# A change to a kernel

A Trainium2 kernel in Tile. Each change is traced through the code before it is run; then its result is given, and at the end why.

## The inputs

From the reference program:

~~~python
D_MODEL = 1024
BATCH = 1
SEQ = 4096
DEPTH = 1
ATTN_WIDTH = D_MODEL // 2
HGRN_WIDTH = D_MODEL - ATTN_WIDTH
MIX_WIDTH = ATTN_WIDTH + HGRN_WIDTH
ATTN_HEAD_DIM = 64
ATTN_HEADS = ATTN_WIDTH // ATTN_HEAD_DIM
HGRN_EXPAND = 128
HGRN_HEADS = HGRN_WIDTH // HGRN_EXPAND
DILATED_PATTERNS = ((128, 1), (512, 4), (2048, 16))
ATTN_BLOCK = 128
ROPE_THETA = 500000.0
ROPE_DIMS = ATTN_HEAD_DIM // 4
HGRN_CHUNK = 64
NORM_EPS = 1e-6
IN_COLS = 4 * ATTN_WIDTH + 4 * HGRN_WIDTH
kernel_name = "hymba_dilated_attn_hgrn2_hybrid"
_first_inputs = setup_inputs
_narrow_inputs = setup_inputs
_drawn_inputs = setup_inputs
def setup_inputs(seed: int = 0) -> dict:
    key = jax.random.key(seed)
    ks = jax.random.split(key, 10)
    x = jax.random.normal(ks[0], (BATCH, SEQ, D_MODEL), jnp.float32)
    offset = jax.random.randint(ks[1], (BATCH, 1), 0, 4096, dtype=jnp.int32)
    positions = (offset + jnp.arange(SEQ, dtype=jnp.int32)[None, :]).astype(jnp.int32)
    w_in = jax.random.normal(ks[2], (DEPTH, D_MODEL, IN_COLS), jnp.float32) * D_MODEL ** -0.5
    w_out = jax.random.normal(ks[3], (DEPTH, MIX_WIDTH, D_MODEL), jnp.float32) * MIX_WIDTH ** -0.5
    mix_norm_w = 1.0 + 0.02 * jax.random.normal(ks[4], (DEPTH, D_MODEL), jnp.float32)
    attn_out_norm_w = 1.0 + 0.02 * jax.random.normal(ks[5], (DEPTH, ATTN_WIDTH), jnp.float32)
    hgrn_out_norm_w = 1.0 + 0.02 * jax.random.normal(ks[6], (DEPTH, HGRN_WIDTH), jnp.float32)
    hgrn_lb_raw = 0.1 * jax.random.normal(ks[7], (DEPTH + 1, HGRN_WIDTH), jnp.float32)
    final_norm_w = 1.0 + 0.02 * jax.random.normal(ks[8], (D_MODEL,), jnp.float32)
    return {"x": x, "positions": positions, "w_in": w_in, "w_out": w_out,
            "mix_norm_w": mix_norm_w, "attn_out_norm_w": attn_out_norm_w,
            "hgrn_out_norm_w": hgrn_out_norm_w, "hgrn_lb_raw": hgrn_lb_raw,
            "final_norm_w": final_norm_w}
def setup_inputs(seed=0):
    import zlib
    import numpy as np
    out = dict(_first_inputs(seed))
    spreads = {}
    factors = {}
    for name, (base, spread) in spreads.items():
        noise = np.random.default_rng([zlib.crc32(name.encode()), seed]).standard_normal(out[name].shape)
        drawn = base * np.exp(spread * noise) if base else spread * noise
        out[name] = __import__('jax').numpy.asarray(drawn.astype(out[name].dtype))
    for name, factor in factors.items():
        out[name] = (out[name] * factor).astype(out[name].dtype)
    return out
def setup_inputs(seed=0):
    out = dict(_narrow_inputs(seed))
    wider = {'mix_norm_w': 3.6,
     'attn_out_norm_w': 8.65,
     'hgrn_out_norm_w': 8.59,
     'hgrn_lb_raw': 12.0,
     'final_norm_w': 3.37}
    for name, times in wider.items():
        mean = out[name].mean()
        out[name] = (mean + times * (out[name] - mean)).astype(out[name].dtype)
    return out
def setup_inputs(seed=0):
    import zlib
    import numpy as np
    out = dict(_drawn_inputs(seed))
    spreads = {}
    factors = {}
    for name, (base, spread) in spreads.items():
        noise = np.random.default_rng([zlib.crc32(name.encode()), seed]).standard_normal(out[name].shape)
        drawn = base * np.exp(spread * noise) if base else spread * noise
        out[name] = __import__('jax').numpy.asarray(drawn.astype(out[name].dtype))
    for name, factor in factors.items():
        out[name] = (out[name] * factor).astype(out[name].dtype)
    return out
~~~

## The kernel

This version passes the check below.

~~~python
from contextlib import ExitStack
import numpy as np
import concourse.bacc as bacc
import concourse.bass as bass
import concourse.tile as tile
from concourse import mybir
from concourse._compat import with_exitstack
from concourse.bass_utils import run_bass_kernel_spmd
F32 = mybir.dt.float32
F32R = mybir.dt.float32r
I32 = mybir.dt.int32
U8 = mybir.dt.uint8
AF = mybir.ActivationFunctionType
ALU = mybir.AluOpType
AX = mybir.AxisListType
PSUM = bass.MemoryType.PSUM
DRAM = bass.MemoryType.DRAM
S = 4096
D = 1024
NB = 32
KT = 8
NH = 8
EPS = 1e-6
NEG = -1e30
TWO_PI = 6.283185307179586
C1 = 6.28125
C2 = float(np.float32(1.9353071795e-03))
C3 = TWO_PI - C1 - C2
MAGIC = 12582912.0
BIG = 1.0e19
ORDER = ["A0", "A1", "A2", "A3", "H0", "H1", "H2", "H3"]
def cols(t, r, d, j, n, p=slice(None)):
    return t[p].rearrange("p (g r u) -> p r g u", r=d, u=8)[:, r, 16 * j : 16 * (j + n)]
@with_exitstack
def layer(ctx: ExitStack, tc: tile.TileContext, x, xT, xP, pos, w_in, w_out, nw, anw, hnw, lbraw, fnw,
          ident_in, mask_in, trih_in, invf_in, out):
    nc = tc.nc
    V, A, G, T = nc.vector, nc.scalar, nc.gpsimd, nc.tensor
    dma = nc.sync.dma_start
    const = ctx.enter_context(tc.tile_pool(name="const", bufs=1))
    dram = ctx.enter_context(tc.tile_pool(name="scratch", bufs=1, space=DRAM))
    qk_d = [dram.tile([128, 4, S], F32, name=f"qk_d{p}") for p in range(4)]
    v_d = [dram.tile([S, 2, 128], F32, name=f"v_d{p}") for p in range(4)]
    xh_d = [dram.tile([4, 128, 1024], F32, name=f"xh_d{t}") for t in range(NB // 2)]
    sg_d = dram.tile([S, 512], F32, name="sg_d")
    y_d = dram.tile([S, D], F32, name="y_d")
    ml_d = dram.tile([NH, 2, 2, S], F32, name="ml_d")
    omlb_d = dram.tile([1, 512], F32, name="omlb_d")
    rstd_d = dram.tile([1, S], F32, name="rstd_d")
    ident = const.tile([128, 128], F32, name="ident")
    mask = const.tile([128, 3, 256], F32, name="mask")
    caus = const.tile([128, 128], U8, name="caus")
    nwt = const.tile([128, KT], F32, name="nwt")
    nnwt = const.tile([128, KT], F32, name="nnwt")
    mid = ExitStack()
    wp = mid.enter_context(tc.tile_pool(name="wp", bufs=8))
    xp = mid.enter_context(tc.tile_pool(name="xp", bufs=2))
    one = ExitStack()
    p1p = one.enter_context(tc.tile_pool(name="p1p", bufs=2))
    ssq = p1p.tile([128, NB], F32, name="ssq", bufs=1)
    rstd = p1p.tile([128, NB], F32, name="rstd", bufs=1)
    rcos = p1p.tile([128, NB, 16], F32, name="rcos", bufs=1)
    rsin = p1p.tile([128, NB, 16], F32, name="rsin", bufs=1)
    rstdn = const.tile([128, NB], F32, name="rstdn")
    dma(nwt, nw)
    V.tensor_scalar(nnwt, nwt, -1.0, None, op0=ALU.mult)
    def rotary_tables():
        su = p1p.tile([128, 2, 512], F32, name="C", bufs=3).rearrange("p g c -> p (g c)")
        ang, kk, wrap = (su[:, 256 * i : 256 * (i + 1)].rearrange("p (b e) -> p b e", e=8) for i in range(3))
        pf, inv, pt = su[:, 768 : 768 + NB], su[:, 800:808], su[:, 832 : 832 + NB].bitcast(I32)
        dma(pt, pos)
        dma(inv, invf_in)
        V.tensor_copy(pf, pt)
        V.tensor_tensor(ang, pf.unsqueeze(2).to_broadcast([128, NB, 8]), inv.unsqueeze(1).to_broadcast([128, NB, 8]),
                        op=ALU.mult)
        V.tensor_scalar(kk, ang, 1.0 / TWO_PI, MAGIC, op0=ALU.mult, op1=ALU.add)
        V.tensor_scalar(kk, kk, MAGIC, None, op0=ALU.subtract)
        for c in (C1, C2, C3):
            V.scalar_tensor_tensor(ang, kk, -c, ang, op0=ALU.mult, op1=ALU.add)
        lim = 3.1415925
        V.tensor_scalar(kk, ang, TWO_PI / 4, None, op0=ALU.add)
        V.tensor_scalar(wrap, kk, TWO_PI / 2, -TWO_PI, op0=ALU.is_gt, op1=ALU.mult)
        V.tensor_tensor(kk, kk, wrap, op=ALU.add)
        for t in (ang, kk):
            V.tensor_scalar(t, t, lim, -lim, op0=ALU.min, op1=ALU.max)
        A.activation(rsin[:, :, 8:16], ang, AF.Sin)
        V.tensor_scalar(rsin[:, :, 0:8], rsin[:, :, 8:16], -1.0, None, op0=ALU.mult)
        for n in range(2):
            A.activation(rcos[:, :, 8 * n : 8 * n + 8], kk, AF.Sin)
    def constants():
        trih = p1p.tile([128, 128], F32, name="trih", tag="gvA", bufs=1)
        for t, src in ((ident, ident_in), (mask, mask_in), (trih, trih_in)):
            dma(t, src)
        V.tensor_scalar(caus, trih, 0.0, None, op0=ALU.is_gt)
    def lower_bounds():
        lb = p1p.tile([4, 2, 128], F32, name="lb", tag="sg")
        mx = p1p.tile([4, 128], F32, name="lbm", bufs=1)
        dma(lb, lbraw.rearrange("t (h e) -> h t e", h=4))
        V.tensor_max(mx, lb[:, 0], lb[:, 1])
        for t in range(2):
            V.tensor_sub(lb[:, t], lb[:, t], mx)
        A.activation(lb, lb, AF.Exp)
        V.tensor_add(mx, lb[:, 0], lb[:, 1])
        V.reciprocal(mx, mx)
        V.tensor_mul(mx, mx, lb[:, 1])
        dma(omlb_d.rearrange("o (h e) -> (o h) e", h=4), mx)
    def rsqrt(pool, u, n, scale, eps, tag):
        m = pool.tile([128, n], F32, name=tag + "m")
        V.tensor_scalar(m, u, scale, eps, op0=ALU.mult, op1=ALU.add)
        r = pool.tile([128, n], F32, name=tag + "r")
        A.activation(r, m, AF.Ln)
        A.activation(r, r, AF.Exp, scale=-0.5)
        q = pool.tile([128, n], F32, name=tag + "q")
        V.tensor_mul(q, r, r)
        V.tensor_mul(q, q, m)
        V.tensor_scalar(q, q, -0.5, 1.5, op0=ALU.mult, op1=ALU.add)
        V.tensor_mul(r, r, q)
        return r
    def after(i, j):
        tc.add_manual_dep(i.ins, j.ins.name, mybir.DependencyInfo(mybir.DependencyClass.NoSync, mybir.DependencyReason.DATA),
                          reason="order of accumulation groups in a bank")
    def fetch_w(g, k, rp, tag, bufs):
        raw = rp.tile([128, 512], F32, name=tag, bufs=bufs)
        dma(raw, w_in[g, k])
        return raw
    def load_w(g, raws=()):
        for k in range(KT):
            raw = raws[k] if k < len(raws) else fetch_w(g, k, xp, "raw", 3)
            hi = wp.tile([128, 512], F32R, name="whi", bufs=8)
            lo = wp.tile([128, 512], F32R, name="wlo", bufs=8)
            for c, s in ((slice(0, 128), nnwt), (slice(128, 512), nwt)):
                A.activation(hi[:, c], raw[:, c], AF.Copy, scale=s[:, k : k + 1])
                V.scalar_tensor_tensor(lo[:, c], raw[:, c], s[:, k : k + 1], hi[:, c].bitcast(F32),
                                       op0=ALU.mult, op1=ALU.subtract)
            yield hi, lo
    def split_tile(src, lo_eng, pool, tag, bufs):
        t = pool.tile([128, 1024], F32R, name=tag, bufs=bufs)
        hi, lo = t[:, 0:512], t[:, 512:1024]
        A.activation(hi, src, AF.Copy)
        lo_eng.tensor_tensor(lo, src, hi.bitcast(F32), op=ALU.subtract)
        return t
    def parts(t):
        return t[:, 0:512], t[:, 512:1024]
    def project(X, W):
        ps = ps_t.tile([128, 512], F32, name="att")
        for k in range(KT):
            hi, lo = X[k // 4]
            c = slice((k % 4) * 128, (k % 4 + 1) * 128)
            whi, wlo = W[k]
            T.matmul(ps, hi[:, c], whi, start=(k == 0), stop=False)
            T.matmul(ps, hi[:, c], wlo, start=False, stop=False)
            T.matmul(ps, lo[:, c], whi, start=False, stop=(k == KT - 1))
        return ps
    def load_pair(t, g):
        res = []
        with tc.high_priority():
            for q in range(4):
                if g == 4:
                    raw = xp.tile([128, 512], F32, name="raw", bufs=3)
                    dma(raw, xP[t, :, q * 512 : (q + 1) * 512])
                    xs = split_tile(raw, G, xp, "xs", 5)
                    dma(xh_d[t][q], xs.bitcast(F32))
                else:
                    xs = xp.tile([128, 1024], F32R, name="xs", bufs=5)
                    dma(xs.bitcast(F32), xh_d[t][q])
                res.append(parts(xs))
        return res
    def accumulate(groups):
        first = None
        for k in range(KT):
            for g, (o, pairs) in enumerate(groups):
                for n, (l, r) in enumerate(pairs(k)):
                    m = T.matmul(o, l, r, start=first is None, stop=(k == KT - 1 and g == len(groups) - 1 and n == 2))
                    if first is None:
                        first = m
                    elif k == 0 and n == 0:
                        after(m, first)
    def project_T(X, W):
        ps = ps_p.tile([128, 512], F32, name="proj")
        def pairs(c):
            def f(k):
                xs = slice(k % 2 * 256, k % 2 * 256 + 256)
                (xh, xl), (wh, wl) = X[k // 2], W[k]
                return (wh[:, c], xh[:, xs]), (wh[:, c], xl[:, xs]), (wl[:, c], xh[:, xs])
            return f
        accumulate([(ps[:, 256 * n : 256 * (n + 1)], pairs(slice(128 * n, 128 * (n + 1)))) for n in range(2)])
        return ps
    def project_N(X, W):
        ps = ps_p.tile([128, 512], F32, name="proj")
        def pairs(n):
            def f(k):
                a = k % 2 * 256 + n * 128
                xs, c = slice(a, a + 128), slice(256, 512)
                (xh, xl), (wh, wl) = X[k // 2], W[k]
                return (xh[:, xs], wh[:, c]), (xh[:, xs], wl[:, c]), (xl[:, xs], wh[:, c])
            return f
        accumulate([(ps[:, 256 * n : 256 * (n + 1)], pairs(n)) for n in range(2)])
        return ps
    def row_stats(t):
        s2 = p1p.tile([128, 2, 2], F32, name="s2")
        for i in range(2):
            for h in range(2):
                xr = xp.tile([128, 512], F32, name="raw", bufs=3)
                dma(xr, x[(2 * t + i) * 128 : (2 * t + i + 1) * 128, h * 512 : (h + 1) * 512])
                A.activation(xr, xr, AF.Square, accum_out=s2[:, i, h : h + 1])
        V.tensor_add(ssq[:, 2 * t : 2 * t + 2], s2[:, :, 0], s2[:, :, 1])
        r = rsqrt(p1p, ssq[:, 2 * t : 2 * t + 2], 2, 1.0 / D, EPS, "rs")
        V.tensor_copy(rstd[:, 2 * t : 2 * t + 2], r)
    def sigm(e):
        V.tensor_scalar(e, e, BIG, 1.0, op0=ALU.min, op1=ALU.add)
        A.activation(e, e, AF.Ln)
        A.activation(e, e, AF.Exp, scale=-1.0)
    def attn_rows(P, b, C, gv):
        bs = slice(b * 128, (b + 1) * 128)
        t2 = p1p.tile([128, 2, 4, 16], F32, name="rot")
        c = C[:, :, 0:256].rearrange("p g (q e) -> p g q e", q=4)
        for n in range(2):
            sn = rsin[:, b : b + 1, 8 * n : 8 * n + 8].unsqueeze(1).to_broadcast([128, 2, 4, 8])
            V.tensor_mul(t2[:, :, :, 8 * n : 8 * n + 8], c[:, :, :, 8 - 8 * n : 16 - 8 * n], sn)
        c16 = c[:, :, :, 0:16]
        V.tensor_mul(c16, c16, rcos[:, b : b + 1, :].unsqueeze(1).to_broadcast([128, 2, 4, 16]))
        V.tensor_add(c16, c16, t2)
        hl = p1p.tile([128, 2, 2, 128], F32R, name="hl")
        rv = C[:, :, 256:384].rearrange("p g (q e) -> p g q e", q=2)
        V.tensor_copy(hl[:, :, :, 0:64], rv)
        G.tensor_tensor(hl[:, :, :, 64:128], rv, hl[:, :, :, 0:64].bitcast(F32), op=ALU.subtract)
        for g in range(2):
            dma(v_d[2 * P + g][bs], hl[:, g].bitcast(F32))
        pt_ = ps_x.tile([128, 512], F32, name="tr")
        for g in range(2):
            for q in range(2):
                T.transpose(pt_[:, g * 256 + q * 128 : g * 256 + (q + 1) * 128], C[:, g, q * 128 : (q + 1) * 128], ident)
        st = p1p.tile([128, 2, 4, 128], F32R, name="stk")
        p4 = pt_.rearrange("p (g n c) -> p g n c", g=2, n=2)
        A.activation(st[:, :, 0:2], p4, AF.Copy)
        V.tensor_sub(st[:, :, 2:4], p4, st[:, :, 0:2].bitcast(F32))
        for g in range(2):
            dma(qk_d[2 * P + g][:, :, bs], st[:, g].bitcast(F32))
        e = p1p.tile([128, 2, 128], F32, name="sg")
        A.activation(e, C[:, :, 384:512], AF.Exp, scale=-1.0)
        sigm(e)
        V.tensor_mul(e, e, C[:, :, 384:512])
        V.tensor_mul(e, e, gv)
        dma(sg_d[bs, P * 256 : (P + 1) * 256], e.rearrange("p g c -> p (g c)"))
    hst = {}
    def load_vec(pool, p):
        c = slice(p * 128, (p + 1) * 128)
        v0 = pool.tile([128, 128], F32, name="gv0H", bufs=1)
        dma(v0, hnw[:, c].partition_broadcast(128))
        v1 = pool.tile([128, 2], F32, name="gv1", bufs=2)
        dma(v1[:, 0:1], omlb_d[:, c].rearrange("o c -> c o"))
        V.tensor_scalar(v1[:, 1:2], v1[:, 0:1], -1.0, None, op0=ALU.mult)
        return v0, v1
    def hgrn_gates(t, ps):
        omlb, nomlb = hvec[1][:, 0:1], hvec[1][:, 1:2]
        rb = hp.tile([128, 256], F32, name="hrb", bufs=1)
        dma(rb, rstd_d[:, t * 256 : (t + 1) * 256].partition_broadcast(128))
        z = hp.tile([128, 2, 256], F32, name="hz", bufs=1)
        e = hp.tile([128, 2, 256], F32, name="he", bufs=1)
        V.tensor_tensor(z, ps.rearrange("p (a c) -> p a c", a=2), rb.unsqueeze(1).to_broadcast([128, 2, 256]), op=ALU.mult)
        A.activation(e, z, AF.Exp, scale=-1.0)
        sigm(e)
        G.tensor_tensor(z[:, 1], z[:, 1], e[:, 1], op=ALU.mult)
        cum = hp.tile([128, 256], F32, name="hcum", bufs=1)
        A.activation(cum, e[:, 0], AF.Ln, scale=nomlb, bias=1.0)
        V.tensor_tensor_scan(cum, keep, cum, 0.0, op0=ALU.mult, op1=ALU.add)
        c2 = cum.rearrange("p (n c) -> p n c", n=2)
        V.scalar_tensor_tensor(c2, c2[:, :, 127:128].to_broadcast([128, 2, 128]), -0.5, c2, op0=ALU.mult, op1=ALU.add)
        ea = hp.tile([128, 256], F32, name="hea", bufs=2)
        A.activation(ea, cum, AF.Exp)
        A.activation(cum, cum, AF.Exp, scale=-1.0)
        qd = hp.tile([128, 256], F32, name="hqd", bufs=2)
        G.tensor_tensor(qd, z[:, 1], ea, op=ALU.mult)
        kd = hp.tile([128, 256], F32, name="hkd", bufs=2)
        V.scalar_tensor_tensor(kd, e[:, 0], omlb, cum, op0=ALU.mult, op1=ALU.mult)
        return qd, kd, ea
    def hgrn_values(t, ps):
        n0 = 2 * t % 4
        if n0 == 0:
            hst["gv"] = hp.tile([128, 4, 256], F32, name="hgv", bufs=2)
            hst["ss"] = hp.tile([128, 4], F32, name="hss", bufs=2)
        gv = hst["gv"][:, n0 : n0 + 2]
        for n in range(2):
            b = 2 * t + n
            A.activation(gv[:, n], ps[:, 256 * n : 256 * (n + 1)], AF.Copy, scale=rstdn[:, b : b + 1])
        e = hp.tile([128, 2, 128], F32, name="heg", bufs=1)
        A.activation(e, gv[:, :, 0:128], AF.Exp, scale=-1.0)
        sigm(e)
        G.tensor_tensor(gv[:, :, 0:128], gv[:, :, 0:128], e, op=ALU.mult)
        G.tensor_tensor(gv[:, :, 0:128], gv[:, :, 0:128], hvec[0].unsqueeze(1).to_broadcast([128, 2, 128]), op=ALU.mult)
    def hgrn_block(hh, b, qd, kd, g):
        st = hst
        vo = st["gv"][:, b % 4, 128:256]
        p = ps_h.tile([128, 512], F32, name=f"hp{b % 2 + 1}")
        T.transpose(p[:, 0:128], kd, ident)
        k = hp.tile([128, 128], F32, name="hk", bufs=2)
        A.activation(k, p[:, 0:128], AF.Copy)
        T.matmul(p[0:64, 0:128], kd[:, 0:64], qd, start=True, stop=True)
        T.matmul(p[64:128, 64:128], kd[:, 64:128], qd[:, 64:128], start=True, stop=True)
        att = atts[b % 2]
        V.copy_predicated(att, caus, p[:, 0:128])
        kv = T.matmul(p[:, 128:256], k, vo, start=True, stop=True)
        po = p[:, 256:384]
        o1 = T.matmul(po, att, vo, start=True, stop=(b == 0))
        after(o1, kv)
        if b > 0:
            sp = hp.tile([128, 128], F32, name="hs", bufs=2)
            V.tensor_scalar(sp, st["R"], st["g"], g, op0=ALU.mult, op1=ALU.mult)
            T.matmul(po, qd, sp, start=False, stop=True)
        R = hp.tile([128, 128], F32, name="hR", bufs=2)
        if b > 0:
            V.tensor_add(R, p[:, 128:256], sp)
        else:
            V.tensor_copy(R, p[:, 128:256])
        st["R"], st["g"] = R, g
        A.activation(vo, po, AF.Copy)
        A.activation(p[:, 384:512], vo, AF.Square, accum_out=st["ss"][:, b % 4 : b % 4 + 1])
        if b % 4 == 3:
            r = rsqrt(hp, st["ss"], 4, 1.0 / 128, EPS, "hr")
            gv = st["gv"]
            for i in range(4):
                V.scalar_tensor_tensor(gv[:, i, 128:256], gv[:, i, 128:256], r[:, i : i + 1], gv[:, i, 0:128],
                                       op0=ALU.mult, op1=ALU.mult)
            b0 = b - 3
            yv = y_d[b0 * 128 : (b0 + 4) * 128, 512 + hh * 128 : 512 + (hh + 1) * 128].rearrange("(i r u) c -> i u r c", r=16, u=8)
            for i in range(4):
                dma(yv[i], gv[:, i, 128:256])
    def load_qk(h, c0, n):
        cs = slice(c0, c0 + n)
        qk = qk_d[h // 2][64 * (h % 2) : 64 * (h % 2) + 64]
        for t, u0, u1 in ((KH, 1, 1), (KL, 3, 3), (QS, 0, 2)):
            dma(t[0:64, cs].bitcast(F32), qk[:, u0, cs])
            dma(t[64:128, cs].bitcast(F32), qk[:, u1, cs])
    def queries(d, r, j0):
        if d == 1:
            return QS[:, 128 * j0 : 128 * (j0 + 4)]
        q = tp.tile([128, 512], F32R, name="qc", bufs=2)
        if d == 16:
            v = QS.rearrange("p (g r u) -> p r g u", r=16, u=8)[:, r : r + 2]
            G.tensor_copy(q.rearrange("p (r g u) -> p r g u", r=2, u=8), v)
        else:
            G.tensor_copy(q.rearrange("p (g u) -> p g u", u=8), cols(QS, r, d, j0, 4))
        return q
    def score(h, d, r, j0, q, ml, loc):
        ps = ps_t.tile([128, 512], F32, name="att")
        pt = tp.tile([128, 512], F32, name="pt", bufs=5)
        off = 0
        parts = []
        for j in (j0, j0 + 1):
            nk = 2 if j else 1
            o = ps[:, off : off + 128 * nk]
            ks = (r, d, j - nk + 1, nk)
            T.matmul(o, q[:, j % 2 * 128 : (j % 2 + 1) * 128], cols(KH, *ks), start=True, stop=False)
            T.matmul(o, q[:, j % 2 * 128 : (j % 2 + 1) * 128], cols(KL, *ks), start=False, stop=True)
            parts.append((j, nk, o, off))
            off += 128 * nk
        for j, nk, o, off in parts:
            if d == 1:
                m, l = ml[:, 0, j, 2:3], ml[:, 1, j, 2:3]
            else:
                c = j * d + r
                m, l = ml[:, 0, c : c + 1], ml[:, 1, c : c + 1]
            p_ = pt[:, off : off + 128 * nk]
            V.tensor_tensor_reduce(out=p_, in0=o, in1=mask[:, (1, 4, 16).index(d), 256 - 128 * nk : 256], scale=-0.125, scalar=3e38,
                                   op0=ALU.add, op1=ALU.min, accum_out=m)
            A.activation(p_, p_, AF.Exp, scale=-1.0, bias=m, accum_out=l)
            for k in range(nk):
                loc[(j - nk + 1 + k, j)] = pt[:, off + 128 * k : off + 128 * (k + 1)]
    def flip(d, j0, nb, loc):
        units = [(k, q) for k in (j0, j0 + 1) for q in (k, k + 1) if q < nb]
        w = 128 * len(units)
        ps = ps_t.tile([128, 512], F32, name="att")
        for n, u in enumerate(units):
            T.transpose(ps[:, n * 128 : (n + 1) * 128], loc[u], ident)
        ph = tp.tile([128, 512], F32R, name="ph", bufs=4)
        pl = tp.tile([128, 512], F32R, name="pl", bufs=4)
        A.activation(ph[:, :w], ps[:, :w], AF.Copy)
        V.tensor_sub(pl[:, :w], ps[:, :w], ph[:, :w].bitcast(F32))
        return {u: (ph, pl, n * 128) for n, u in enumerate(units)}
    def weigh(seq, out):
        po = ps_o.tile([128, 512], F32, name="po")
        steps = [(v, pp[:, o : o + 128 * n], c, n) for (v, (ph, pl, o), c, n) in seq for pp in (ph, pl)]
        for s, (v, rh, c, n) in enumerate(steps):
            T.matmul(po[:, 128 * c : 128 * (c + n)], v, rh, start=(s == 0), stop=(s == len(steps) - 1))
        return po
    def other(po, o, c=slice(0, 512)):
        t = tp.tile([128, 512], F32, name="pot", bufs=2)
        A.activation(t[o : o + 64, c], po[64 - o : 128 - o, c], AF.Copy)
        return t[o : o + 64, c]
    def exchange(h, di, ml, nat):
        d = (16, 4)[di]
        md = ml_d[h, di]
        ps = ps_t.tile([64, 128], F32, name="att")
        T.transpose(ps, ml.rearrange("i q c -> i (q c)"), ident)
        mt = tp.tile([64, 128], F32, name="mt", tag="mr", bufs=1)
        V.tensor_copy(mt, ps)
        for q in range(2):
            if d == 16:
                mv = md[q].rearrange("(j g r u) -> j r g u", g=16, r=d, u=8)
                for j in range(2):
                    dma(mv[j], mt[32 * q + 16 * j : 32 * q + 16 * (j + 1)].rearrange("r (g u) -> r g u", u=8))
            else:
                mv = md[q].rearrange("(j g r u) -> r j g u", g=16, r=d, u=8)
                for r in range(d):
                    dma(mv[r], mt[32 * q + r : 32 * (q + 1) : d].rearrange("j (g u) -> j g u", u=8))
        mr = tp.tile([32, 2, 128], F32, name="mr", tag="mr", bufs=1)
        dma(mr, md.rearrange("q (b i) -> b q i", i=128))
        return mr
    def arrive(di, mr, nat):
        ps = ps_t.tile([128, 2, 32], F32, name="att")
        for q in range(2):
            T.transpose(ps[:, q], mr[:, q], ident[0:32, 0:32])
        V.tensor_copy(nat[:, :, :, di], ps)
    def head(h):
        p, i = h // 2, h % 2
        nat = tp.tile([128, 2, NB, 3], F32, name="nat", bufs=2)
        pend = []
        for di, d in enumerate((16, 4, 1)):
            nb = NB // d
            sv = v_d[p].rearrange("(j g r u) q c -> r j g u q c", g=16, r=d, u=8)
            ml = nat if d == 1 else tp.tile([128, 2, NB], F32, name="ml", bufs=1)
            loc = {}
            ready = []
            for r in range(d):
                loc[r] = {}
                for j in range(0, nb, 2):
                    ready.append(("s", r, j))
            flips = [(r, j, min(j + 2, nb - 2)) for r in range(d) for j in range(0, nb, 2)]
            fl, carry, grp = {}, None, []
            vh = None
            for n in range(len(ready) + 2):
                if n < len(ready):
                    _, r, j = ready[n]
                    if n % 2 == 0:
                        qc = queries(d, r, j)
                    score(h, d, r, j, qc[:, 256 * (n % 2) : 256 * (n % 2 + 1)], ml, loc[r])
                    yield 1.0
                done = n - 2
                while flips and flips[0][0] * (nb // 2) + flips[0][2] // 2 <= done:
                    r, j, _ = flips.pop(0)
                    first = (j % 4 == 0) if d != 16 else (r % 2 == 0)
                    if first:
                        vh = tp.tile([128, 4, 128], F32R, name="vh", bufs=3)
                        if d == 16:
                            for n2 in range(4):
                                dma(vh[:, n2].bitcast(F32), sv[r + n2 // 2, n2 % 2, :, :, i, :])
                        elif d == 4:
                            for n2 in range(4):
                                dma(vh[:, n2].bitcast(F32), sv[r, j + n2, :, :, i, :])
                        else:
                            dma(vh.bitcast(F32), v_d[p][j * 128 : (j + 4) * 128, i, :].rearrange("(j p) c -> p j c", p=128))
                        fl = {}
                    f = flip(d, j, nb, loc[r])
                    fl.update({(r,) + u: x for u, x in f.items()})
                    yield 1.0
                    if first:
                        continue
                    if d == 16:
                        r0 = r - 1
                        seq = [(vh[:, 2 * n2], fl[(r0 + n2, 0, 0)], 2 * n2, 2) for n2 in range(2)]
                        seq += [(vh[:, 2 * n2 + 1], fl[(r0 + n2, 1, 1)], 2 * n2 + 1, 1) for n2 in range(2)]
                        po = weigh(seq, None)
                        pv = po.rearrange("p (r g u) -> p r g u", r=2, u=8)
                        V.tensor_tensor(OA[0:64].rearrange("p (g r u) -> p r g u", r=16, u=8)[:, r0 : r0 + 2],
                                        pv[0:64], other(po, 0).rearrange("p (r g u) -> p r g u", r=2, u=8), op=ALU.add)
                        yield 1.0
                        continue
                    j0 = j - 2
                    if j0 == 0:
                        carry = None
                    seq = [(vh[:, n2], fl[(r, j0 + n2, j0 + n2)], n2, 2) for n2 in (0, 2, 1)]
                    seq.append((vh[:, 3], fl[(r, j0 + 3, j0 + 3)], 3, 1))
                    if carry is not None:
                        seq.append(carry + (0, 1))
                    po = weigh(seq, None)
                    if j0 + 4 < nb:
                        carry = (vh[:, 3], fl[(r, j0 + 3, j0 + 4)])
                    if d == 4:
                        V.tensor_tensor(cols(OA, r, 4, j0, 4, slice(64, 128)), po[64:128].rearrange("p (g u) -> p g u", u=8),
                                        other(po, 64).rearrange("p (g u) -> p g u", u=8), op=ALU.add)
                        yield 1.0
                        continue
                    g = j0 // 4
                    if g % 2 == 0:
                        o1 = tp.tile([128, 512], F32, name="o1", bufs=2)
                    c1 = slice(256 * (g % 2), 256 * (g % 2 + 1))
                    for e, c in ((0, slice(0, 256)), (64, slice(256, 512))):
                        V.tensor_tensor(o1[e : e + 64, c1], po[e : e + 64, c], other(po, e, c), op=ALU.add)
                    if h + 1 < NH and g:
                        load_qk(h + 1, 512 * (g - 1), 512)
                        if g == 7:
                            load_qk(h + 1, 512 * g, 512)
                    yield 1.0
                    if g % 2:
                        yield from finish(h, 4 * (g - 1), o1, nat)
                if di and n == 3:
                    arrive(di - 1, pend.pop(), nat)
            if d != 1:
                pend.append(exchange(h, di, ml, nat))
    def finish(h, b0, o1, nat):
        bs = slice(b0 * 128, (b0 + 8) * 128)
        sg = tp.tile([128, 8, 64], F32, name="sgt", bufs=1)
        dma(sg, sg_d[bs, 64 * h : 64 * h + 64].rearrange("(i p) c -> p i c", p=128))
        nm, ls = nat[:, 0, b0 : b0 + 8], nat[:, 1, b0 : b0 + 8]
        top = tp.tile([128, 8], F32, name="top", bufs=1)
        V.tensor_reduce(top, nm, axis=AX.X, op=ALU.min)
        wt = tp.tile([128, 8, 3], F32, name="wt", bufs=1)
        V.tensor_sub(wt, top.unsqueeze(2).to_broadcast([128, 8, 3]), nm)
        A.activation(wt, wt, AF.Exp)
        dw = tp.tile([128, 8, 3], F32, name="dw", bufs=1)
        V.tensor_mul(dw, wt, ls)
        den = tp.tile([128, 8], F32, name="den", bufs=1)
        V.reduce_sum(den, dw, axis=AX.X)
        V.tensor_mul(den, den, den)
        pr = tp.tile([128, 8, 3, 64], F32, name="pr", bufs=1)
        for u in range(4):
            ps = ps_t.tile([128, 2, 3, 64], F32, name="att")
            b = u // 2 * 4 + u % 2
            for n in range(2):
                c = slice((b0 + b + 2 * n) * 128, (b0 + b + 2 * n + 1) * 128)
                T.transpose(ps[:, n, 0:2].rearrange("p a b -> p (a b)"), OA[:, c], ident)
            T.transpose(ps[:, :, 2], o1[:, u * 128 : (u + 1) * 128], ident)
            bs2 = slice(b, b + 3, 2)
            V.tensor_tensor(pr[:, bs2], ps, wt[:, bs2].unsqueeze(3).to_broadcast([128, 2, 3, 64]), op=ALU.mult)
            yield 1.0
        num = pr[:, :, 1]
        G.tensor_tensor(num, pr[:, :, 0], num, op=ALU.add)
        G.tensor_tensor(num, num, pr[:, :, 2], op=ALU.add)
        sq = pr[:, :, 0]
        A.activation(sq, num, AF.Square)
        ss = tp.tile([128, 8], F32, name="nss", bufs=1)
        V.reduce_sum(ss, sq, axis=AX.X)
        V.scalar_tensor_tensor(ss, den, 64 * EPS, ss, op0=ALU.mult, op1=ALU.add)
        r = rsqrt(tp, ss, 8, 1.0 / 64, 0.0, "nr")
        G.tensor_tensor(num, num, r.unsqueeze(2).to_broadcast([128, 8, 64]), op=ALU.mult)
        G.tensor_tensor(num, num, sg, op=ALU.mult)
        dma(y_d[bs, 64 * h : 64 * h + 64].rearrange("(i p) c -> p i c", p=128), num)
        yield 0.5
    HEAD_COST = 48 * 2 + 24 + 4 * 4.5
    def attention():
        for c0 in range(0, S, 1024):
            load_qk(0, c0, 1024)
            yield 0.0
        for h in range(NH):
            yield from head(h)
    def take(budget):
        while budget > 0 and queue:
            c = next(queue[0], None)
            if c is None:
                queue.pop(0)
            else:
                budget -= c
        return budget
    psq = ExitStack()
    ps_m = psq.enter_context(tc.tile_pool(name="ps_m", bufs=5, space=PSUM))
    ps_x = psq.enter_context(tc.tile_pool(name="ps_x", bufs=3, space=PSUM))
    w1 = one.enter_context(tc.tile_pool(name="w1", bufs=20))
    def plain_w(P, j):
        res = []
        for k in range(4):
            raw = fetch_w(2 * P, 4 * j + k, xp, "raw", 3)
            hi = wp.tile([128, 512], F32R, name="whi", bufs=8)
            lo = wp.tile([128, 512], F32R, name="wlo", bufs=8)
            s = nwt[:, 4 * j + k : 4 * j + k + 1]
            A.activation(hi, raw, AF.Copy, scale=s)
            V.scalar_tensor_tensor(lo, raw, s, hi.bitcast(F32), op0=ALU.mult, op1=ALU.subtract)
            res.append((hi, lo))
        return res
    def summed_w(P, W):
        W.update({n: [None] * 4 for n in ("T1", "T2", "T3", "T4", "B22")})
        for k in range(4):
            B = []
            for j in range(2):
                tag, shape, bufs, dt = ("stk", [128, 2, 4, 128], 2, F32R) if 2 * k + j in (3, 4) else ("C", [128, 2, 512], 3, F32)
                r = p1p.tile(shape, dt, name=tag, bufs=bufs)
                if dt == F32R:
                    r = r.rearrange("p n q c -> p n (q c)").bitcast(F32)
                s = nwt[:, 4 * j + k : 4 * j + k + 1]
                for n in range(2):
                    dma(r[:, n], w_in[2 * P + n, 4 * j + k])
                    A.activation(r[:, n], r[:, n], AF.Copy, scale=s)
                B += [r[:, 0], r[:, 1]]
            b11, b12, b21, b22 = B
            def unit(name, src):
                W[name][k] = parts(split_tile(src, V, w1, "tw", 20))
            unit("B22", b22)
            V.tensor_tensor(b11, b12, b11, op=ALU.subtract)
            t2 = p1p.tile([128, 512], F32, name="tmp", bufs=2)
            V.tensor_tensor(t2, b22, b11, op=ALU.subtract)
            unit("T2", t2)
            unit("T1", b11)
            V.tensor_tensor(b12, b22, b12, op=ALU.subtract)
            unit("T3", b12)
            V.tensor_tensor(b21, b21, t2, op=ALU.subtract)
            unit("T4", b21)
    def load_unit(t, then=None):
        a, X = {}, {}
        for i, j in ((0, 0), (1, 0), (1, 1), (0, 1)):
            a[i, j] = p1p.tile([128, 512], F32, name="xr", bufs=5)
            dma(a[i, j], xT[2 * t + i, :, j * 512 : (j + 1) * 512])
        def split(name, src, eng):
            X[name] = parts(split_tile(src, eng, *((p1p, "ss", 3) if name in ("S2", "S3", "S4") else (xp, "xs", 5))))
        split("A11", a[0, 0], V)
        if then:
            then()
        s1 = p1p.tile([128, 512], F32, name="tmp", bufs=2)
        G.tensor_tensor(s1, a[1, 1], a[1, 0], op=ALU.add)
        s2 = p1p.tile([128, 512], F32, name="tmp", bufs=2)
        G.tensor_tensor(s2, s1, a[0, 0], op=ALU.subtract)
        split("S2", s2, V)
        split("A12", a[0, 1], G)
        split("S1", s1, G)
        V.tensor_tensor(a[1, 0], a[0, 0], a[1, 0], op=ALU.subtract)
        split("S3", a[1, 0], G)
        G.tensor_tensor(s2, a[0, 1], s2, op=ALU.subtract)
        split("S4", s2, G)
        split("A22", a[1, 1], G)
        return X
    def half(ps, X, W, start=True):
        for k in range(4):
            c = slice(k * 128, (k + 1) * 128)
            (hi, lo), (whi, wlo) = X, W[k]
            T.matmul(ps, hi[:, c], whi, start=start and k == 0, stop=False, skip_group_check=not start)
            T.matmul(ps, hi[:, c], wlo, start=False, stop=False, skip_group_check=not start)
            T.matmul(ps, lo[:, c], whi, start=False, stop=(k == 3), skip_group_check=not start)
    def plain_products(t, X, W, C0, third=True):
        pa = ps_m.tile([128, 512], F32, name="m")
        half(pa, X["A11"], W["B11"])
        u2 = p1p.tile([128, 512], F32, name="u2", bufs=2)
        A.activation(u2, pa, AF.Copy)
        pe = None
        if third:
            pe = ps_m.tile([128, 512], F32, name="m")
            half(pe, X["S4"], W["B22"])
        half(pa, X["A12"], W["B21"], start=False)
        A.activation(C0[:, 0], pa, AF.Copy, scale=rstd[:, 2 * t : 2 * t + 1])
        return u2, pe
    def unit_rows(P, t, X, W, gv, C0, begun):
        u2, pe = begun
        b0, b1 = 2 * t, 2 * t + 1
        C1 = p1p.tile([128, 2, 512], F32, name="C", bufs=3)
        if pe is None:
            pe = ps_m.tile([128, 512], F32, name="m")
            half(pe, X["S4"], W["B22"])
        pb = ps_m.tile([128, 512], F32, name="m")
        half(pb, X["S2"], W["T2"])
        V.tensor_tensor(u2, pb, u2, op=ALU.add)
        pc = ps_m.tile([128, 512], F32, name="m")
        half(pc, X["S1"], W["T1"])
        u4 = p1p.tile([128, 512], F32, name="u4", bufs=1)
        V.tensor_tensor(u4, pc, u2, op=ALU.add)
        V.tensor_tensor(C0[:, 1], pe, u4, op=ALU.add)
        A.activation(C0[:, 1], C0[:, 1], AF.Copy, scale=rstd[:, b0 : b0 + 1])
        pd = ps_m.tile([128, 512], F32, name="m")
        half(pd, X["S3"], W["T3"])
        V.tensor_tensor(C1[:, 1], pd, u4, op=ALU.add)
        half(pd, X["A22"], W["T4"], start=False)
        V.tensor_tensor(C1[:, 0], pd, u2, op=ALU.add)
        A.activation(C1, C1, AF.Copy, scale=rstd[:, b1 : b1 + 1])
        attn_rows(P, b0, C0, gv)
        attn_rows(P, b1, C1, gv)
    def row_tile():
        return p1p.tile([128, 2, 512], F32, name="C", bufs=3)
    rotary_tables()
    W = {"B11": plain_w(0, 0)}
    def tables_done():
        tc.strict_bb_all_engine_barrier()
        A.preload_act_table_set("natural_log_exp_and_others")
    X = load_unit(0, tables_done)
    W["B21"] = plain_w(0, 1)
    summed_w(0, W)
    constants()
    for P in range(2):
        if P:
            W = {"B11": plain_w(1, 0), "B21": plain_w(1, 1)}
            summed_w(1, W)
        gv = p1p.tile([128, 2, 128], F32, name="gvA", bufs=1)
        dma(gv, anw[:, P * 256 : (P + 1) * 256].rearrange("o (g c) -> o g c", g=2).partition_broadcast(128))
        early = None
        for t in range(NB // 2):
            if not P and t != 1:
                row_stats(t)
            if early:
                C0, begun = early
                early = None
            else:
                C0 = row_tile()
                begun = plain_products(t, X, W, C0)
            Xn = load_unit((t + 1) % (NB // 2)) if (P, t) != (1, NB // 2 - 1) else None
            if (P, t) == (0, 0):
                row_stats(1)
                C0n = row_tile()
                early = C0n, plain_products(1, Xn, W, C0n, third=False)
            unit_rows(P, t, X, W, gv, C0, begun)
            X = Xn
            if (P, t) == (0, 3):
                lower_bounds()
            if (P, t) == (1, 2):
                pr_ = ps_x.tile([128, 512], F32, name="tr")
                T.transpose(pr_[0:32, 0:128], rstd, ident)
                rr = p1p.tile([32, 128], F32, name="rr", bufs=1)
                V.tensor_copy(rr.rearrange("b (u r) -> b r u", r=16), pr_[0:32, 0:128].rearrange("b (r u) -> b r u", u=8))
                T.transpose(pr_[:, 128:160], rr, ident[0:32, 0:32])
                V.tensor_copy(rstdn, pr_[:, 128:160])
                dma(rstd_d.rearrange("o (b p) -> (o b) p", p=128), rr)
    one.close()
    psq.close()
    ps_p = ctx.enter_context(tc.tile_pool(name="ps_p", bufs=1, space=PSUM))
    ps_t = ctx.enter_context(tc.tile_pool(name="ps_t", bufs=4, space=PSUM))
    ps_o = ctx.enter_context(tc.tile_pool(name="ps_o", bufs=1, space=PSUM))
    ps_h = ctx.enter_context(tc.tile_pool(name="ps_h", bufs=1, space=PSUM))
    two = ExitStack()
    big = two.enter_context(tc.tile_pool(name="big", bufs=1))
    tp = two.enter_context(tc.tile_pool(name="tp", bufs=2))
    QS = big.tile([128, S], F32R, name="QS")
    KH = big.tile([128, S], F32R, name="KH")
    KL = big.tile([128, S], F32R, name="KL")
    OA = big.tile([128, S], F32, name="OA")
    queue = [attention()]
    rate = NH * HEAD_COST / (4 * NB - 20)
    left = 0.0
    three = ExitStack()
    hp = three.enter_context(tc.tile_pool(name="hp", bufs=1))
    atts = []
    for i in range(2):
        t = hp.tile([128, 128], F32, name=f"att{i}", bufs=1)
        V.memset(t, 0.0)
        atts.append(t)
    keep = hp.tile([128, 256], F32, name="keep", bufs=1)
    V.memset(keep, 1.0)
    V.memset(keep[:, 0:256:128], 0.0)
    X = load_pair(0, 4)
    W = list(load_w(4))
    for _ in range(4):
        next(queue[0])
    for g in range(4, 8):
        hvec = load_vec(hp, g - 4)
        for t in range(NB // 2):
            qd, kd, ea = hgrn_gates(t, project_T(X, W))
            hgrn_values(t, project_N(X, W))
            if (g, t) != (7, NB // 2 - 1):
                X = load_pair((t + 1) % (NB // 2), g + (t + 1) // (NB // 2))
            for n in range(2):
                c = slice(128 * n, 128 * (n + 1))
                hgrn_block(g - 4, 2 * t + n, qd[:, c], kd[:, c], ea[:, 128 * n + 127 : 128 * n + 128])
                left = take(left + rate)
        if g < 7:
            W = list(load_w(g + 1))
    def fetch_wo(n, k, rp, tag, bufs):
        raw = rp.tile([128, 512], F32, name=tag, bufs=bufs)
        dma(raw, w_out[k * 128 : (k + 1) * 128, n * 512 : (n + 1) * 512])
        return raw
    def split_wo(raw, hi, lo):
        A.activation(hi, raw, AF.Copy)
        V.tensor_sub(lo, raw, hi.bitcast(F32))
        return hi, lo
    def load_y(b):
        res = []
        for hf in range(2):
            yt = xp.tile([128, 512], F32, name="raw", bufs=3)
            dma(yt, y_d[b * 128 : (b + 1) * 128, hf * 512 : (hf + 1) * 512])
            pt_ = ps_h.tile([128, 512], F32, name=f"hp{hf + 1}")
            for k in range(4):
                c = slice(k * 128, (k + 1) * 128)
                T.transpose(pt_[:, c], yt[:, c], ident)
            res.append(parts(split_tile(pt_, V, xp, "xs", 5)))
        return res
    WO = [[], []]
    for k in range(KT):
        raw = fetch_wo(0, k, xp, "raw", 3)
        WO[0].append(split_wo(raw, wp.tile([128, 512], F32R, name="whi", bufs=8), wp.tile([128, 512], F32R, name="wlo", bufs=8)))
    three.close()
    fp = two.enter_context(tc.tile_pool(name="fp", bufs=2))
    raws = [fetch_wo(1, k, fp, "woraw", 4) for k in range(4)]
    fnwt = fp.tile([128, D], F32, name="fnwt", bufs=1)
    dma(fnwt, fnw.partition_broadcast(128))
    take(10 ** 9)
    Y = [load_y(0), load_y(1)]
    ps0 = [project(Y[0], WO[0]), project(Y[1], WO[0])]
    w1hi = big.tile([128, S], F32R, name="w1hi", tag="QS")
    w1lo = big.tile([128, S], F32R, name="w1lo", tag="KH")
    xr4 = big.tile([128, S], F32, name="xr4", tag="KL")
    for k in range(KT):
        raw = raws[k] if k < 4 else fetch_wo(1, k, fp, "woraw", 4)
        c = slice(k * 512, (k + 1) * 512)
        WO[1].append(split_wo(raw, w1hi[:, c], w1lo[:, c]))
    xrs = {}
    def residual(b, n, ps):
        if b not in xrs:
            xrs[b] = xr4[:, b % 4 * D : (b % 4 + 1) * D]
            dma(xrs[b], x[b * 128 : (b + 1) * 128, :])
        cn = slice(n * 512, (n + 1) * 512)
        V.tensor_add(xrs[b][:, cn], ps, xrs[b][:, cn])
    def final_norm(b):
        xr = xrs.pop(b)
        ss = fp.tile([128, 2], F32, name="fss")
        for n in range(2):
            sq = fp.tile([128, 512], F32, name="fsq")
            A.activation(sq, xr[:, n * 512 : (n + 1) * 512], AF.Square, accum_out=ss[:, n : n + 1])
        V.tensor_add(ss[:, 0:1], ss[:, 0:1], ss[:, 1:2])
        r = rsqrt(fp, ss[:, 0:1], 1, 1.0 / D, EPS, "fr")
        V.scalar_tensor_tensor(xr, xr, r, fnwt, op0=ALU.mult, op1=ALU.mult)
        dma(out[b * 128 : (b + 1) * 128, :].rearrange("(u r) c -> r u c", r=16), xr)
    for b in range(2):
        residual(b, 0, ps0[b])
    for b in range(2):
        residual(b, 1, project(Y[b], WO[1]))
        final_norm(b)
    Yn = load_y(2)
    for b in range(2, NB):
        Yb, Yn = Yn, load_y(b + 1) if b + 1 < NB else None
        for n in range(2):
            residual(b, n, project(Yb, WO[n]))
        final_norm(b)
    two.close()
    mid.close()
def kernel(x, positions, w_in, w_out, mix_norm_w, attn_out_norm_w, hgrn_out_norm_w, hgrn_lb_raw, final_norm_w):
    f = np.float32
    xs = np.ascontiguousarray(x[0])
    xc = np.ascontiguousarray(xs.reshape(NB, 8, 16, D).transpose(0, 2, 1, 3)).reshape(S, D)
    xT = np.ascontiguousarray(xc.reshape(NB, 128, KT, 128).transpose(0, 3, 2, 1)).reshape(NB, 128, D)
    idx = []
    for name in ORDER:
        p = int(name[1])
        if name[0] == "A":
            for t in range(4):
                idx.append(np.arange(128) + 512 * t + 128 * p)
        else:
            for t in (1, 0, 3, 2):
                idx.append(np.arange(128) + 2048 + 512 * t + 128 * p)
    idx = np.concatenate(idx)
    w = np.ascontiguousarray(w_in[0][:, idx].reshape(KT, 128, 8, 512).transpose(2, 0, 1, 3))
    i = np.arange(128)
    ms = []
    for m in (16, 4, 1):
        n = m * (i // (8 * m) * 8 + i % 8) + i // 8 % m
        for lower in (False, True):
            ms.append(np.where((n[:, None] >= n[None, :]) if lower else (n[:, None] <= n[None, :]), 0.0, NEG).astype(f))
    arrays = {
        "x": xc,
        "xT": xT,
        "xP": np.ascontiguousarray(xs.reshape(NB // 2, 256, KT, 128).transpose(0, 3, 2, 1)).reshape(NB // 2, 128, 2 * D),
        "pos": np.ascontiguousarray(positions[0].reshape(NB, 8, 16).transpose(2, 1, 0).reshape(128, NB)),
        "w_in": w,
        "w_out": np.ascontiguousarray(w_out[0]),
        "nw": np.ascontiguousarray(mix_norm_w[0].reshape(KT, 128).T),
        "anw": np.ascontiguousarray(attn_out_norm_w[0].reshape(1, 512)),
        "hnw": np.ascontiguousarray(hgrn_out_norm_w[0].reshape(1, 512)),
        "lbraw": np.ascontiguousarray(hgrn_lb_raw),
        "fnw": np.ascontiguousarray(final_norm_w.reshape(1, D)),
        "ident_in": np.eye(128, dtype=f),
        "mask_in": np.concatenate(ms, axis=1).reshape(128, 3, 256),
        "trih_in": ((i[:, None] <= i[None, :]) - 0.5).astype(f),
        "invf_in": np.tile((f(500000.0) ** (-np.arange(8, dtype=f) * f(0.125))).astype(f), (128, 1)),
    }
    nc = bacc.Bacc("TRN2", target_bir_lowering=False, num_devices=1)
    args = [nc.dram_tensor(n, a.shape, mybir.dt.from_np(a.dtype), kind="ExternalInput").ap() for n, a in arrays.items()]
    o = nc.dram_tensor("out", (S, D), F32, kind="ExternalOutput").ap()
    with tile.TileContext(nc, schedule_with_timeline_sim=True) as tc:
        layer(tc, *args, o)
    r = run_bass_kernel_spmd(nc, [arrays], core_ids=[0])
    return r.results[0]["out"].reshape(1, S, D)
~~~

## The check

Each version is built for the chip and then run in the instruction-level simulator with its race detector on. The run must end, and the outputs must be finite and agree with the reference within bounds. A version can fail by a data race, a semaphore race, a deadlock, NaN or inf, wrong values, a read of memory that it has not written, or a refusal by the build. The simulator fills memory that was never written with NaN and refuses most reads of bytes that still belong to an earlier tile. Tile gives a tile its slot at its first write; tiles of one tag take their slots in the order in which the code first writes them, while other ready work may be reordered; a deadlock over slots is found when the kernel is built. The race detector takes semaphore waits and drains, with what follows from them, as order. Queue order serves between TensorE's matmuls and transposes, except in the row-tile case below; on another engine it does not order a compute instruction's write after an earlier compute instruction's read, whatever the distance. It also counts as data races, when nothing orders them, two engines on one PSUM bank and 32-partition quadrant, reads included; two matmuls from different row tiles of one tiling mode into one bank and quadrant; and two Pool instructions in which different Q7 cores both read or both write the same 16 partitions, the cores being counted from each operand's start partition. A wait on an engine's compute instruction covers its earlier compute instructions. Most reads of SBUF or PSUM bytes last written under another tensor's name are refused, padding included.

## Change 1, to the kernel above

~~~diff
--- before.py
+++ after.py
@@ -288,40 +288,54 @@
         sigm(e)
         G.tensor_tensor(gv[:, :, 0:128], gv[:, :, 0:128], e, op=ALU.mult)
         G.tensor_tensor(gv[:, :, 0:128], gv[:, :, 0:128], hvec[0].unsqueeze(1).to_broadcast([128, 2, 128]), op=ALU.mult)
-    def hgrn_block(hh, b, qd, kd, g):
-        st = hst
-        vo = st["gv"][:, b % 4, 128:256]
-        p = ps_h.tile([128, 512], F32, name=f"hp{b % 2 + 1}")
-        T.transpose(p[:, 0:128], kd, ident)
-        k = hp.tile([128, 128], F32, name="hk", bufs=2)
-        A.activation(k, p[:, 0:128], AF.Copy)
-        T.matmul(p[0:64, 0:128], kd[:, 0:64], qd, start=True, stop=True)
-        T.matmul(p[64:128, 64:128], kd[:, 64:128], qd[:, 64:128], start=True, stop=True)
-        att = atts[b % 2]
-        V.copy_predicated(att, caus, p[:, 0:128])
-        kv = T.matmul(p[:, 128:256], k, vo, start=True, stop=True)
-        po = p[:, 256:384]
-        o1 = T.matmul(po, att, vo, start=True, stop=(b == 0))
-        after(o1, kv)
-        if b > 0:
-            sp = hp.tile([128, 128], F32, name="hs", bufs=2)
-            V.tensor_scalar(sp, st["R"], st["g"], g, op0=ALU.mult, op1=ALU.mult)
-            T.matmul(po, qd, sp, start=False, stop=True)
-        R = hp.tile([128, 128], F32, name="hR", bufs=2)
-        if b > 0:
-            V.tensor_add(R, p[:, 128:256], sp)
-        else:
-            V.tensor_copy(R, p[:, 128:256])
-        st["R"], st["g"] = R, g
-        A.activation(vo, po, AF.Copy)
-        A.activation(p[:, 384:512], vo, AF.Square, accum_out=st["ss"][:, b % 4 : b % 4 + 1])
-        if b % 4 == 3:
+    def hgrn_pair(hh, t, qd, kd, ea):
+        st, n0 = hst, 2 * t % 4
+        p = ps_h.tile([128, 512], F32, name="hp1")
+        both = [slice(128 * n, 128 * (n + 1)) for n in range(2)]
+        vo = [st["gv"][:, n0 + n, 128:256] for n in range(2)]
+        for c in both:
+            T.transpose(p[:, c], kd[:, c], ident)
+        k = hp.tile([128, 256], F32, name="hk", bufs=1)
+        A.activation(k, p[:, 0:256], AF.Copy)
+        for c in both:
+            T.matmul(p[0:64, c], kd[:, c.start : c.start + 64], qd[:, c], start=True, stop=True)
+        for c in both:
+            T.matmul(p[64:128, c.start + 64 : c.stop], kd[:, c.start + 64 : c.stop], qd[:, c.start + 64 : c.stop],
+                     start=True, stop=True)
+        for c in both:
+            V.copy_predicated(att[:, c], caus, p[:, c])
+        last = None
+        for n, c in enumerate(both):
+            last = T.matmul(p[:, 256 + 128 * n : 384 + 128 * n], k[:, c], vo[n], start=True, stop=True)
+        for n, c in enumerate(both):
+            b = 2 * t + n
+            if b:
+                sp = hp.tile([128, 128], F32, name="hs", bufs=2)
+                V.tensor_scalar(sp, st["R"], st["g"], None, op0=ALU.mult)
+            m = T.matmul(p[:, c], att[:, c], vo[n], start=True, stop=(b == 0))
+            after(m, last)
+            last = m
+            if b:
+                last = T.matmul(p[:, c], qd[:, c], sp, start=False, stop=True)
+                after(last, m)
+            R = hp.tile([128, 128], F32, name="hR", bufs=2)
+            kv = p[:, 256 + 128 * n : 384 + 128 * n]
+            if b:
+                V.tensor_add(R, kv, sp)
+            else:
+                V.tensor_copy(R, kv)
+            st["R"], st["g"] = R, ea[:, c.stop - 1 : c.stop]
+        vo2 = st["gv"][:, n0 : n0 + 2, 128:256]
+        A.activation(vo2, p[:, 0:256].rearrange("p (n c) -> p n c", n=2), AF.Copy)
+        for n in range(2):
+            A.activation(k[:, 0:128], vo[n], AF.Square, accum_out=st["ss"][:, n0 + n : n0 + n + 1])
+        if n0 == 2:
             r = rsqrt(hp, st["ss"], 4, 1.0 / 128, EPS, "hr")
             gv = st["gv"]
             for i in range(4):
                 V.scalar_tensor_tensor(gv[:, i, 128:256], gv[:, i, 128:256], r[:, i : i + 1], gv[:, i, 0:128],
                                        op0=ALU.mult, op1=ALU.mult)
-            b0 = b - 3
+            b0 = 2 * t - 2
             yv = y_d[b0 * 128 : (b0 + 4) * 128, 512 + hh * 128 : 512 + (hh + 1) * 128].rearrange("(i r u) c -> i u r c", r=16, u=8)
             for i in range(4):
                 dma(yv[i], gv[:, i, 128:256])
@@ -705,7 +719,7 @@
                 dma(rstd_d.rearrange("o (b p) -> (o b) p", p=128), rr)
     one.close()
     psq.close()
-    ps_p = ctx.enter_context(tc.tile_pool(name="ps_p", bufs=1, space=PSUM))
+    ps_p = ctx.enter_context(tc.tile_pool(name="ps_p", bufs=2, space=PSUM))
     ps_t = ctx.enter_context(tc.tile_pool(name="ps_t", bufs=4, space=PSUM))
     ps_o = ctx.enter_context(tc.tile_pool(name="ps_o", bufs=1, space=PSUM))
     ps_h = ctx.enter_context(tc.tile_pool(name="ps_h", bufs=1, space=PSUM))
@@ -721,11 +735,8 @@
     left = 0.0
     three = ExitStack()
     hp = three.enter_context(tc.tile_pool(name="hp", bufs=1))
-    atts = []
-    for i in range(2):
-        t = hp.tile([128, 128], F32, name=f"att{i}", bufs=1)
-        V.memset(t, 0.0)
-        atts.append(t)
+    att = hp.tile([128, 256], F32, name="att", bufs=1)
+    V.memset(att, 0.0)
     keep = hp.tile([128, 256], F32, name="keep", bufs=1)
     V.memset(keep, 1.0)
     V.memset(keep[:, 0:256:128], 0.0)
@@ -740,10 +751,9 @@
             hgrn_values(t, project_N(X, W))
             if (g, t) != (7, NB // 2 - 1):
                 X = load_pair((t + 1) % (NB // 2), g + (t + 1) // (NB // 2))
-            for n in range(2):
-                c = slice(128 * n, 128 * (n + 1))
-                hgrn_block(g - 4, 2 * t + n, qd[:, c], kd[:, c], ea[:, 128 * n + 127 : 128 * n + 128])
-                left = take(left + rate)
+            left = take(left + rate)
+            hgrn_pair(g - 4, t, qd, kd, ea)
+            left = take(left + rate)
         if g < 7:
             W = list(load_w(g + 1))
     def fetch_wo(n, k, rp, tag, bufs):
@@ -759,7 +769,7 @@
         for hf in range(2):
             yt = xp.tile([128, 512], F32, name="raw", bufs=3)
             dma(yt, y_d[b * 128 : (b + 1) * 128, hf * 512 : (hf + 1) * 512])
-            pt_ = ps_h.tile([128, 512], F32, name=f"hp{hf + 1}")
+            pt_ = ps_p.tile([128, 512], F32, name="proj")
             for k in range(4):
                 c = slice(k * 128, (k + 1) * 128)
                 T.transpose(pt_[:, c], yt[:, c], ident)
~~~

### Trace

**Step 1. Hunks in order.**
- Hunk 1 replaces `hgrn_block` by `hgrn_pair`. One bank, `hp1`, now serves two blocks: columns 0:256 hold transposes, then scores, then outputs; columns 256:512 hold two `kv` products. `hk` becomes [128,256] with bufs=1, Square output goes to `k[:, 0:128]`, and the `tensor_scalar` for `sp` loses its second scalar.
- Hunk 2 changes `ps_p` from bufs=1 to bufs=2.
- Hunk 3 merges `atts` into one `att` of [128,256], zeroed once.
- Hunk 4 calls `take`, then `hgrn_pair`, then `take`.
- Hunk 5 moves `load_y` from `hp1`/`hp2` to `ps_p` "proj".

**Step 2. PSUM space.** Does it still fit 8 banks? proj 2 + att 4 + po 1 + hp1 1 = 8, and the tag `hp2` is gone, so before it was 1+4+1+2 = 8. It fits. SBUF: `hk` was 2 × 512 B and is now 1 × 1024 B; `att` likewise. There is no growth.

**Step 3. Accumulation bits in the shared bank.** Could one group's start clear another open group? The transposes, four score matmuls and two `kv` matmuls are each whole in one instruction. The only multi-matmul groups are `att` × `vo`, then `qd` × `sp`, on `p[:, c]`. For n=0, t=1: `after(m, last)` puts m behind the second `kv`, and `after(last, m)` puts the second matmul behind m. For n=1 the new m follows `last`, the closed n=0 group. The Trainium skill, on PSUM, says a start clears bits and not data, so the `kv` columns keep their values. These dependencies close it.

**Step 4. Masked scores.** Rows 64:128 of the first 64 columns of each block are not overwritten by scores and still hold transposed `kd`. `caus` is true only where row ≤ column, so those places are never copied. `att` was zeroed over 256 columns by `V.memset(att, 0.0)`, and the same places are rewritten each time. Nothing unwritten is read.

**Step 5. Races on the bank.** Vector reads `p[:, c]` and `kv`, Scalar reads `p[:, 0:256]`, and TensorE writes. All accesses are to one tile, so the dependencies of same-bank pairs are generated. `m` overwrites score columns after `copy_predicated` has read them; that write-after-read is tracked. The score matmuls contract over all 128 partitions, so no different row tiles arise. `k` is read by `kv` and later overwritten by Square, also tracked. No gap shows.

**Step 6. Slots.** `hea` has two slots: at trip t, `st["g"]` refers to `ea` of t-1 and the current one is live. The pair at t ends its use of t-1 before gates at t+1 need that slot. `hs` and `hR` have two slots and are first written in order; R of b-1 is last read for `sp` of b, before R of b+1 is written. `proj` is released by gates and values before the next trip. In `load_y`, two `proj` tiles are each read by the split and freed. No cycle is found.

**Step 7. Operands.** `tensor_scalar` with one pointer scalar and None is a form used elsewhere, with [128,1] in SBUF. `vo2` is a three-dimensional SBUF output of Copy from PSUM viewed as (n c), shapes [128,2,128] on both sides. The Square accumulators land at `n0+n`: 0,1 for even t and 2,3 for odd t. `n0 == 2` gives `b0 = 2t-2`: t=1 gives 0, t=15 gives 28. These indices are right.

**Step 8. The state recurrence.** Is the dropped factor supplied elsewhere? In `hgrn_gates`, `cum` becomes cum − last/2, and `ea = exp(cum)`, so column 127 is g = exp(last/2). `qd` carries exp(cum − last/2) and `kd` its inverse. True state: S_b = g_b·(KV_b + g_b·S_{b-1}). With R_b the bracket, S_{b-1} = g_{b-1}R_{b-1}, so the seed must be `R·g_{b-1}·g_b`. The old line did this with `st["g"], g, op0=mult, op1=mult`. The new line is `V.tensor_scalar(sp, st["R"], st["g"], None, op0=ALU.mult)`. Only g_{b-1} is present.

No hunk touches `hgrn_gates`, and `st["g"]` is set to `ea[:, c.stop - 1 : c.stop]`, a single block's g. For b=0 there is no seed, so block 0 is right. For b=1, `sp` = R_0·g_0, which lacks g_1. The same happens at b=16 and b=31.

**Step 9. Size of the error.** `qd` × `sp` should give q·exp(cum)·S; it gives that with each channel divided by g_b. Log decay per token is ln(1 − omlb·sigmoid(·)). `hgrn_lb_raw` has spread 0.1 × 12 = 1.2 per row, so the logit of `omlb` has spread about 1.7. A middling channel (omlb 0.5) decays about 0.3 per token, so 1/g is about e^19. Each head has 128 channels, and several have omlb above 0.95, with decay 0.73 to 0.8; 64 tokens give 1/g of about e^47 to e^51, or 1e20 to 1e22.

At the first rows of a block, `qd` is then about 1e21 while `sp` is of order one, since g_{b-1} only brings R back to S. The output in `p[:, c]` is finite but about 1e20 to 1e21.

**Step 10. Does it stay finite?** `A.activation(k[:, 0:128], vo[n], AF.Square, accum_out=...)` squares about 1e21 to 1e42, above the fp32 limit 3.4e38. The sum `ss` is inf. In `rsqrt`, m is inf, Ln is inf, Exp(−0.5·inf) is 0, then `q = r*r*m` is 0·inf = NaN and r is NaN. It multiplies `gv`, goes to `y_d`, and the output projection spreads it over the row. The overflow threshold on the output is about 1.8e19, or e^44; heads with channels near omlb 0.97 pass it in most blocks.

**Step 11. Weighing.** Slots, banks, bits and operands close. The missing g_b is certain on every schedule from block 1 on. Finite wrong values would follow were the decays milder, but with the widened lower bounds the square should overflow first. The forecast is non-finite values, with wrong values as the second possibility.

Verdict before the run: it produces NaN or inf (chance of passing: 3 in 100).

### Result

The version produced NaN or inf.

~~~text
NonfiniteError: dt.float32@hgv_7349_set+384:[[1024, 128], [1, 128]]_acted has 599 nonfinite elements, 3.656005859375%
~~~

## Trying a fix

Steps 8 to 10 found this fault. The message's `hgv` at `+384`, pitch 1024, is `gv[:, 1, 128:256]`, the odd block's `vo[1]`; likely the `Square` overflows in 599 of 16384 elements. The `sp` line must supply the current block's g again.

~~~diff
--- before.py
+++ after.py
@@ -312,5 +312,5 @@
             if b:
                 sp = hp.tile([128, 128], F32, name="hs", bufs=2)
-                V.tensor_scalar(sp, st["R"], st["g"], None, op0=ALU.mult)
+                V.tensor_scalar(sp, st["R"], st["g"], ea[:, c.stop - 1 : c.stop], op0=ALU.mult, op1=ALU.mult)
             m = T.matmul(p[:, c], att[:, c], vo[n], start=True, stop=(b == 0))
             after(m, last)
~~~

The seed becomes R·g_{b-1}·g_b again, so both `qd` × `sp` and the next R are right for either block of a pair. Both scalars are fp32 columns of `ea` tiles, and two `hea` slots suffice because the older tile is last read at n=0. No space is added. The remaining risk is a race or group fault in the shared bank that the overflow hid; the copies wait for all score matmuls, so none is expected. Chance of passing: 90 in 100.

The patched version passed the check.

The pass confirms that the missing g was the fault behind the failure, and shows no race or group fault hidden behind it in the simulator; the patched version was not run on a chip. The patch cures the fault without added order, and takes back one line's factor while the pairing stays. That `Square` was the overflowing instruction remains likely, since the message does not name it.

## Why change 1 failed

`hgrn_gates` centres `cum` by half the block's last value, so the carried state must enter as R·g(previous)·g(current). The rule comes from the code. In the previous kernel `st["g"], g, op0=ALU.mult, op1=ALU.mult` met it. The Trainium skill gives both engines fp32 compute, so a chip would also get a wrong state from the changed line, and would likely overflow too (not run).

The trace in hindsight. Step 8 decided it, by deriving R·g(previous)·g(current) and finding one factor; steps 9 and 10 carried it to the `Square`, which likely is where it overflowed.

Step 7 is wrong where it says that one pointer scalar with None is "a form used elsewhere". Every other `tensor_scalar` with None has an immediate, such as -1.0 or MAGIC; the seed line of the previous kernel had two pointers.

"Most blocks" in step 10 was an estimate; the result shows only one tile with 599 elements. It settles that the run ends on non-finite values and not with finite wrong outputs. The NaN chain through `rsqrt` does not show in the message. The pass of the patched version bears out steps 3 and 5 for the simulator.

To carry over. When a recurrence with centred decay is rewritten, rederive the carried state's scale and check that the factors of both the previous and the current block still multiply the seed. If one is missing, size the excess against the fp32 limit at the next square.
